# A change to a kernel

A Trainium2 kernel in raw Bass. Each change is traced through the code before it is run; then its result is given, and at the end why.

## The inputs

From the reference program:

~~~python
D_MODEL = 1024
BATCH = 1
SEQ = 256
DEPTH = 1
DEC_BATCH = 1
DEC_SEQ = 1024
PAST_LEN = 512
GRID_W = 64
HEAD_DIM = 64
ATTN_SCALE = HEAD_DIM ** -0.5
EPS = 1e-6
NA_HEADS = 8
NA_WIDTH = NA_HEADS * HEAD_DIM
NA_KH = 8
NA_KW = 16
NA_QCB = 16
NA_KCB = 32
NA_NCB = GRID_W // NA_QCB
WA_Q_HEADS = 8
WA_KV_HEADS = 2
WA_GROUP = WA_Q_HEADS // WA_KV_HEADS
WA_WIDTH = WA_Q_HEADS * HEAD_DIM
WA_KV_WIDTH = WA_KV_HEADS * HEAD_DIM
WINDOW = 128
WA_BLOCK = 128
ROPE_HALF = HEAD_DIM // 2
ROPE_BASE = 10000.0
IN_SPLITS = (NA_WIDTH, NA_WIDTH, NA_WIDTH, NA_WIDTH,
             WA_WIDTH, WA_KV_WIDTH, WA_KV_WIDTH, WA_WIDTH,
             D_MODEL, D_MODEL)
D_IN = 4 * NA_WIDTH + 2 * WA_WIDTH + 2 * WA_KV_WIDTH + 2 * D_MODEL
kernel_name = "hybrid_natten_swa_diffusion_step"
_drawn_inputs = setup_inputs
def setup_inputs(seed: int = 0) -> dict:
    key = jax.random.key(seed)
    ks = jax.random.split(key, 20)
    f32 = jnp.float32
    nrm = lambda k, shp, s: jax.random.normal(k, shp, f32) * s
    return {
        "x_prompt": nrm(ks[0], (BATCH, SEQ, D_MODEL), 1.0),
        "x_sample": nrm(ks[1], (DEC_BATCH, DEC_SEQ, D_MODEL), 1.0),
        "cache_a_k": nrm(ks[2], (DEC_BATCH, DEPTH, PAST_LEN, NA_HEADS, HEAD_DIM), 1.0),
        "cache_a_v": nrm(ks[3], (DEC_BATCH, DEPTH, PAST_LEN, NA_HEADS, HEAD_DIM), 1.0),
        "cache_b_k": nrm(ks[4], (DEC_BATCH, DEPTH, PAST_LEN, WA_KV_HEADS, HEAD_DIM), 1.0),
        "cache_b_v": nrm(ks[5], (DEC_BATCH, DEPTH, PAST_LEN, WA_KV_HEADS, HEAD_DIM), 1.0),
        "c": nrm(ks[6], (DEC_BATCH, D_MODEL), 1.0),
        "c_ctx": nrm(ks[7], (D_MODEL,), 1.0),
        "w_ada": nrm(ks[8], (DEPTH, D_MODEL, 3 * D_MODEL), D_MODEL ** -0.5),
        "b_ada": nrm(ks[9], (DEPTH, 3 * D_MODEL), 0.02),
        "w_in": nrm(ks[10], (DEPTH, D_MODEL, D_IN), D_MODEL ** -0.5),
        "rpb_a": nrm(ks[11], (DEPTH, NA_HEADS, 2 * NA_KH - 1, 2 * NA_KW - 1), 0.1),
        "sink_b": nrm(ks[12], (DEPTH, WA_Q_HEADS), 0.5),
        "w_br_a": nrm(ks[13], (DEPTH, NA_WIDTH, D_MODEL), NA_WIDTH ** -0.5),
        "w_br_b": nrm(ks[14], (DEPTH, WA_WIDTH, D_MODEL), WA_WIDTH ** -0.5),
        "w_out": nrm(ks[15], (DEPTH, D_MODEL, D_MODEL), D_MODEL ** -0.5),
        "final_norm_g": 1.0 + nrm(ks[16], (D_MODEL,), 0.02),
    }
def setup_inputs(seed=0):
    import zlib
    import numpy as np
    out = dict(_drawn_inputs(seed))
    spreads = {}
    factors = {'cache_a_k': 3.364,
     'cache_a_v': 3.015,
     'cache_b_k': 3.808,
     'cache_b_v': 3.406,
     'rpb_a': 64.0,
     'sink_b': 28.856,
     'final_norm_g': 8.197}
    for name, (base, spread) in spreads.items():
        noise = np.random.default_rng([zlib.crc32(name.encode()), seed]).standard_normal(out[name].shape)
        drawn = base * np.exp(spread * noise) if base else spread * noise
        out[name] = __import__('jax').numpy.asarray(drawn.astype(out[name].dtype))
    for name, factor in factors.items():
        out[name] = (out[name] * factor).astype(out[name].dtype)
    return out
~~~

## The kernel

This version passes the check below. Parts that the changes do not touch are left out, as marked.

~~~python
from contextlib import ExitStack
import numpy as np
import concourse.bass as bass
from concourse import mybir
F32 = mybir.dt.float32
F32R = mybir.dt.float32r
ALU = mybir.AluOpType
ACT = mybir.ActivationFunctionType
AX = mybir.AxisListType
P = 128
D = 1024
KD = D // P
LAT, PROMPT = 1024, 256
TOK = LAT + PROMPT
PAST = 512
HD = 64
GRID_W = 64
ROWS = LAT // GRID_W
NA_HEADS, NA_KH, NA_KW = 8, 8, 16
QR, QC = 8, 16
KR, KC = 12, 32
NCB = GRID_W // QC
KC0 = [min(max(j * QC - (KC - QC) // 2, 0), GRID_W - KC) for j in range(NCB)]
BIAS_TYPE = [0, 1, 1, 2]
TYPE_BLOCK = [0, 1, 3]
TYPE_OFF = [KC0[j] - j * QC for j in TYPE_BLOCK]
BR, BC = 16, 48
WINDOW = 128
NB = KR * KC
SW = PAST + NB
PAIRS = 4
EPS = 1e-6
QSCALE = -(HD ** -0.5)
BIG = 1e30
VH = 10
UNIT = 320
UNITS = TOK // UNIT
GROUPS = [(0, 512), (512, 512), (1024, 256)]
GATE_BLOCKS = 24
GPP = 3
STEPS = 10
CHUNKS = [1, 1] + [4] * 8
CHUNK0 = [sum(CHUNKS[:s]) for s in range(STEPS)]
NCHUNK = sum(CHUNKS)
def split_mm(eng, out, lhs, rhs, n_k, begun=None):
    for k in range(n_k):
        for i, (a, b) in enumerate(((0, 0), (0, 1), (1, 0))):
            mm = eng.matmul(out, lhs(a, k), rhs(b, k), start=(k == 0 and i == 0), stop=(k == n_k - 1 and i == 2))
            if begun is not None and k == 0 and i == 0:
                mm.then_inc(begun, 1)
    return mm
def split(eng, hi, lo, src, one, hi_sem, hi_value, lo_sem):
    eng.tensor_tensor(hi, src, one[:, :].to_broadcast(list(src.shape)), ALU.mult).then_inc(hi_sem, 1)
    eng.wait_ge(hi_sem, hi_value)
    eng.tensor_tensor(lo, src, hi.bitcast(F32), ALU.subtract).then_inc(lo_sem, 1)
def startup(nc, io, hm, ident, wv, wkb):
    with ExitStack() as ctx:
        def sb(name, shape, dt=F32):
            return ctx.enter_context(nc.sbuf_tensor(name, shape, dt))
        def ps(name, shape):
            return ctx.enter_context(nc.psum_tensor(name, shape, F32))
        def sem(name):
            return nc.alloc_semaphore(name=name)
        XG = [(0, 4), (4, 4), (8, 2)]
# ... lines 65 to 75 left out
        ss = sb("ss", [P, 12])
        rms = sb("rms", [P, 12])
        rstd = sb("rstd", [P, 12])
        epsc = sb("epsc", [P, 1])
        one = sb("one", [P, 1])
# ... lines 81 to 83 left out
        small_in, ident_in, kraw_in, eps_set = sem("small_in"), sem("ident_in"), sem("kraw_in"), sem("eps_set")
        x_in = [sem(f"x_in{g}") for g in range(3)]
        wada_in = [sem(f"wada_in{i}") for i in range(4)]
        vraw_in = [sem(f"vraw_in{i}") for i in range(2)]
        silu_done, wada_used, mod_row, mod_t, mod_c, mod_ready = (
            sem(n) for n in ("silu_done", "wada_used", "mod_row", "mod_t", "mod_c", "mod_ready"))
        sq_done, rms_done, rstd_done, xn_done, xt_done = (
            sem(n) for n in ("sq_done", "rms_done", "rstd_done", "xn_done", "xt_done"))
        h_done, hi_done, lo_done, v_hi, v_lo, k_hi, k_lo = (
            sem(n) for n in ("h_done", "hi_done", "lo_done", "v_hi", "v_lo", "k_hi", "k_lo"))
        block = ctx.enter_context(nc.Block())
# ... lines 95 to 124 left out
        def _(pool):
            pool.memset(epsc[:, :], EPS).then_inc(eps_set, 1)
            pool.memset(one[:, :], 1.0).then_inc(eps_set, 1)
            pool.wait_ge(eps_set, 2)
            for k in range(KD):
                pool.wait_ge(vraw_in[k % 2], 16 * (k // 2 + 1))
                split(pool, wv[:, 0, k, :], wv[:, 1, k, :], vraw[:, k % 2, :], one, v_hi, k + 1, v_lo)
            pool.wait_ge(kraw_in, 16)
            split(pool, wkb[:, 0, :], wkb[:, 1, :], kraw[:, :], one, k_hi, 1, k_lo)
# ... lines 134 to 163 left out
        def _(pe):
            pe.wait_ge(silu_done, 1)
            for i in range(2 * KD):
                k, half = i // 2, i % 2
                pe.wait_ge(wada_in[i % 4], 16 * (i // 4 + 1))
                for c in range(2):
                    mm = pe.matmul(mod_ps[0:2, 2 * half + c, :], scol[:, k, :], wada[:, i % 4, c * 512:(c + 1) * 512],
                                   start=(k == 0), stop=(k == KD - 1))
                mm.then_inc(wada_used, 1)
            pe.wait_ge(ident_in, 16)
            pe.wait_ge(mod_row, 1)
            for b in range(2 * KD):
                mm = pe.transpose(mod_ps[:, 0, 2 * b:2 * b + 2], modrow[0:2, b * P:(b + 1) * P], ident[0:2, 0:2])
            mm.then_inc(mod_t, 1)
            for i, (g, k) in enumerate(chunks):
                pe.wait_ge(xn_done, XG[g][0] + XG[g][1])
                if i >= 2:
                    pe.wait_ge(h_done, i - 1)
                for t in range(XG[g][1]):
                    mm = pe.transpose(t_ps[:, i % 2, t * P:(t + 1) * P], x[:, g % 2, t, k * P:(k + 1) * P], ident[:, :])
                mm.then_inc(xt_done, 1)
# ... lines 185 to 216 left out
def values(nc, io, hm, wv, wkb):
    with ExitStack() as ctx:
        def sb(name, shape, dt=F32):
            return ctx.enter_context(nc.sbuf_tensor(name, shape, dt))
        def ps(name, shape):
            return ctx.enter_context(nc.psum_tensor(name, shape, F32))
        def sem(name):
            return nc.alloc_semaphore(name=name)
# ... lines 225 to 235 left out
        small_in, table_in, silu_done = sem("v_small_in"), sem("v_table_in"), sem("v_silu")
        wg_in = [sem(f"wg_in{i}") for i in range(2)]
        wg_used, g_row, g_out = sem("wg_used"), sem("g_row"), sem("g_out")
        mm_done, v_hi, v_lo, v_copy = sem("v_mm"), sem("v_hi2"), sem("v_lo2"), sem("v_copy")
# ... lines 240 to 243 left out
        block = ctx.enter_context(nc.Block())
        TT = TOK // P
        NU = 2 * TT
        HW = VH * HD // 2
# ... lines 248 to 305 left out
        def _(act):
            act.wait_ge(small_in, 32)
            act.activation(gsc[:, :, :], gcc[:, :, :], ACT.Silu).then_inc(silu_done, 1)
            for u in range(NU):
                t, n = u // 2, u % 2
                act.wait_ge(mm_done, u + 1)
                if t >= 2 and n == 0:
                    act.wait_ge(v_out[t % 2], 16 * (t // 2))
                if t * P >= LAT:
                    act.activation(vout[:, t - LAT // P, n * HW:(n + 1) * HW], v_ps[:, u % 4, 0:HW], ACT.Copy
                                   ).then_inc(v_copy, 1)
                act.activation(vst[:, t % 2, 5 * n:5 * n + 5, 0:HD],
                               v_ps[:, u % 4, 0:HW].rearrange("p (h c) -> p h c", c=HD), ACT.Copy).then_inc(v_hi, 1)
            for g, (t0, n) in enumerate(GROUPS):
                act.wait_ge(mm_done, NU + g + 1)
                if g == 1:
                    act.wait_ge(k_lo, 1)
                if g == 2:
                    act.wait_ge(k_lo, 2)
                act.activation((rot if g == 2 else raw)[:, 0:n], v_ps[:, (NU + g) % 4, 0:n], ACT.Copy).then_inc(k_raw, 1)
        @block.gpsimd
        def _(pool):
            pool.wait_ge(table_in, 32)
            for g, (t0, n) in enumerate(GROUPS[:2]):
                pool.wait_ge(k_swp, g + 1)
                pool.tensor_tensor(swp[:, :], swp[:, :], sin[:, t0:t0 + n], ALU.mult).then_inc(k_sin, 1)
# ... lines 332 to 360 left out
def pairs(nc, io, hm, ident, branch):
    A = branch == "a"
    with ExitStack() as ctx:
        def sb(name, shape, dt=F32):
            return ctx.enter_context(nc.sbuf_tensor(f"{name}_{branch}", shape, dt))
        def ps(name, shape):
            return ctx.enter_context(nc.psum_tensor(f"{name}_{branch}", shape, F32))
        def sem(name):
            return nc.alloc_semaphore(name=f"{name}_{branch}")
        w = sb("w", [P, 3, 2, D], F32R)
        wraw = sb("wraw", [P, D])
# ... lines 372 to 376 left out
        CH = 2 if A else 1
# ... lines 378 to 385 left out
        one, qscale = sb("one", [P, 1]), sb("qscale", [P, 1])
# ... lines 387 to 410 left out
        PROJ = 2 if A else 1
        TILES = PROJ + GPP
        SLOT = [0, 1, 2, 0, 1] if A else [0, 1, 2, 1]
        NG = PROJ * 3
# ... lines 415 to 418 left out
        w_in, q_in = sem("w_in"), sem("q_in")
        craw_in, w_hi, w_lo = sem("craw_in"), sem("w_hi"), sem("w_lo")
        w_begun, w_scaled = sem("w_begun"), sem("w_scaled")
# ... lines 422 to 429 left out
        esk_done, den_done, r_done, p_done = sem("esk_done"), sem("den_done"), sem("r_done"), sem("p_done")
# ... lines 431 to 436 left out
        nsk_done, ones_set = sem("nsk_done"), sem("ones_set")
        block = ctx.enter_context(nc.Block())
        base = 0 if A else PAIRS
        def grid(ap, r0, nr, c0, ncol):
            return ap[..., 0:LAT].rearrange("p (r c) -> p r c", c=GRID_W)[:, r0:r0 + nr, c0:c0 + ncol]
# ... lines 442 to 707 left out
                def high(s, chunks):
                    for c in chunks:
                        n = CHUNK0[s] + c
                        cols = len(chunk_blocks(s)[c]) * P
                        act.wait_ge(t_done, p * NCHUNK + n + 1)
                        if c == 0:
                            act.wait_ge(pva_done, p * STEPS + s)
                        if c == 2:
                            act.wait_ge(pvb_done, p * (STEPS - 2) + s - 2)
                        act.activation(pt[:, 0, c * 512:c * 512 + cols], t_ps[:, n % 2, 0:cols], ACT.Copy
                                       ).then_inc(hi_done, 1)
# ... lines 719 to 829 left out
                def low(s, chunks):
                    for c in chunks:
                        n = CHUNK0[s] + c
                        cols = len(chunk_blocks(s)[c]) * P
                        dve.wait_ge(hi_done, p * NCHUNK + n + 1)
                        dve.tensor_tensor(pt[:, 1, c * 512:c * 512 + cols], t_ps[:, n % 2, 0:cols],
                                          pt[:, 0, c * 512:c * 512 + cols].bitcast(F32), ALU.subtract).then_inc(lo_done, 1)
# ... lines 837 to 918 left out
def merge(nc, io, mg):
    with ExitStack() as ctx:
        def sb(name, shape, dt=F32):
            return ctx.enter_context(nc.sbuf_tensor(f"{name}_m", shape, dt))
        def sem(name):
            return nc.alloc_semaphore(name=f"{name}_m")
        og = sb("og", [P, 2, KD, TOK], F32R)
        wraw = sb("wraw", [P, 2, D])
        w = sb("w", [P, 2, 2, D], F32R)
        gt = sb("gt", [P, 2, 2, 512])
        tp = sb("tp", [P, 2, 2, 512])
        one = sb("one", [P, 1])
        ones_set = sem("ones_set")
        ya = ctx.enter_context(nc.psum_tensor("ya", [P, 4, 512], F32))
        yb = ctx.enter_context(nc.psum_tensor("yb", [P, 4, 512], F32))
        wraw_in = [sem("wraw_in0"), sem("wraw_in1")]
        gt_in = [sem("gt_in0"), sem("gt_in1")]
        w_hi, w_lo, w_begun = sem("w_hi"), sem("w_lo"), sem("w_begun")
        act_done, prod, summed, hi, lo, y_done = (sem(n) for n in ("act", "prod", "summed", "hi", "lo", "y_done"))
        block = ctx.enter_context(nc.Block())
        PIECES = [(e, t0, n) for e in range(2) for t0, n in GROUPS]
        TURNS = KD // 2
        NP = 6 * TURNS
        @block.sync
        def _(sp):
            def load_w(jj, e):
                sp.wait_ge(w_lo, jj * 2)
                sp.dma_start(wraw[:, e, :], io["w_br"][jj * 2 + e]).then_inc(wraw_in[e], 16)
            with sp.Fori(0, TURNS) as b:
                for n, (e, t0, tn) in enumerate(PIECES):
                    if n < 2:
                        sp.wait_ge(prod, b * 6)
                    else:
                        sp.wait_ge(prod, b * 6 + n - 1)
                    sp.dma_start(gt[:, n % 2, 0, 0:tn], io["o_d"][b * 2 + e, :, t0:t0 + tn]).then_inc(gt_in[n % 2], 16)
                    sp.dma_start(gt[:, n % 2, 1, 0:tn], io["gates_d"][b * 2 + e, :, t0:t0 + tn]).then_inc(gt_in[n % 2], 16)
            with sp.Fori(0, TURNS) as jj:
                for n, (e, t0, tn) in enumerate(PIECES):
                    if n % 3 == 0:
                        load_w(jj, e)
                    if n < 2:
                        sp.wait_ge(prod, NP + jj * 12)
                    else:
                        sp.wait_ge(prod, NP + jj * 12 + 2 * (n - 1))
                    for which in range(2):
                        sp.dma_start(gt[:, n % 2, which, 0:tn],
                                     io["gates_d"][jj * 2 + (8 + 8 * which + e), :, t0:t0 + tn]).then_inc(gt_in[n % 2], 16)
        @block.scalar
        def _(act):
            with act.Fori(0, TURNS) as b:
                for n, (e, t0, tn) in enumerate(PIECES):
                    act.wait_ge(gt_in[n % 2], (b * 3 + n // 2 + 1) * 32)
                    act.activation(gt[:, n % 2, 1, 0:tn], gt[:, n % 2, 1, 0:tn], ACT.Silu).then_inc(act_done, 1)
            with act.Fori(0, TURNS) as jj:
                for n, (e, t0, tn) in enumerate(PIECES):
                    act.wait_ge(gt_in[n % 2], (jj * 3 + n // 2 + 1 + NP // 2) * 32)
                    act.activation(gt[:, n % 2, :, 0:tn], gt[:, n % 2, :, 0:tn], ACT.Sigmoid).then_inc(act_done, 1)
                    act.wait_ge(summed, jj * 6 + n + 1)
                    act.activation(mg[:, 0, jj * 2 + e, t0:t0 + tn], tp[:, n % 2, 0, 0:tn], ACT.Copy).then_inc(hi, 1)
        @block.gpsimd
        def _(pool):
            pool.memset(one[:, :], 1.0).then_inc(ones_set, 1)
            pool.wait_ge(ones_set, 1)
            with pool.Fori(0, TURNS) as b:
                for n, (e, t0, tn) in enumerate(PIECES):
                    pool.wait_ge(hi, b * 6 + n + 1)
                    pool.tensor_tensor(og[:, 1, b * 2 + e, t0:t0 + tn], tp[:, n % 2, 0, 0:tn],
                                       og[:, 0, b * 2 + e, t0:t0 + tn].bitcast(F32), ALU.subtract).then_inc(lo, 1)
            with pool.Fori(0, TURNS) as jj:
                for e in range(2):
                    pool.wait_ge(wraw_in[e], (jj + 1) * 16)
                    pool.wait_ge(w_begun, jj * 2 + e)
                    split(pool, w[:, e, 0, :], w[:, e, 1, :], wraw[:, e, :], one, w_hi, jj * 2 + e + 1, w_lo)
                for n, (e, t0, tn) in enumerate(PIECES):
                    pool.wait_ge(hi, NP + jj * 6 + n + 1)
                    pool.tensor_tensor(mg[:, 1, jj * 2 + e, t0:t0 + tn], tp[:, n % 2, 0, 0:tn],
                                       mg[:, 0, jj * 2 + e, t0:t0 + tn].bitcast(F32), ALU.subtract).then_inc(lo, 1)
        @block.tensor
        def _(pe):
            pe.wait_ge(lo, NP)
            with pe.Fori(0, TURNS) as jj:
                for n, (e, t0, tn) in enumerate(PIECES):
                    if n % 3 == 0:
                        pe.wait_ge(w_lo, jj * 2 + e + 1)
                    pe.wait_ge(prod, NP + jj * 12 + (2 * (n - 3) if n > 3 else 0))
                    for br, y in ((0, ya), (1, yb)):
                        split_mm(pe, y[:, n % 4, 0:tn], lambda a, k: w[:, e, a, (4 * br + k) * P:(4 * br + k + 1) * P],
                                 lambda b, k: og[:, b, 4 * br + k, t0:t0 + tn], 4,
                                 w_begun if n % 3 == 0 and br == 0 else None).then_inc(y_done, 1)
        @block.vector
        def _(dve):
            with dve.Fori(0, TURNS) as b:
                for n, (e, t0, tn) in enumerate(PIECES):
                    dve.wait_ge(act_done, b * 6 + n + 1)
                    if n < 2:
                        dve.wait_ge(lo, b * 6)
                    else:
                        dve.wait_ge(lo, b * 6 + n - 1)
                    dve.tensor_tensor(tp[:, n % 2, 0, 0:tn], gt[:, n % 2, 0, 0:tn], gt[:, n % 2, 1, 0:tn], ALU.mult
                                      ).then_inc(prod, 1)
                    dve.wait_ge(prod, b * 6 + n + 1)
                    dve.tensor_copy(og[:, 0, b * 2 + e, t0:t0 + tn], tp[:, n % 2, 0, 0:tn]).then_inc(hi, 1)
            with dve.Fori(0, TURNS) as jj:
                for n, (e, t0, tn) in enumerate(PIECES):
                    dve.wait_ge(act_done, NP + jj * 6 + n + 1)
                    dve.wait_ge(y_done, (jj * 6 + n) * 2 + 2)
                    if n < 2:
                        dve.wait_ge(lo, NP + jj * 6)
                    else:
                        dve.wait_ge(lo, NP + jj * 6 + n - 1)
                    for br, y in ((0, ya), (1, yb)):
                        dve.tensor_tensor(tp[:, n % 2, br, 0:tn], y[:, n % 4, 0:tn], gt[:, n % 2, br, 0:tn], ALU.mult
                                          ).then_inc(prod, 1)
                    dve.wait_ge(prod, NP + (jj * 6 + n) * 2 + 2)
                    dve.tensor_tensor(tp[:, n % 2, 0, 0:tn], tp[:, n % 2, 0, 0:tn], tp[:, n % 2, 1, 0:tn], ALU.add
                                      ).then_inc(summed, 1)
def output(nc, io, mg):
    with ExitStack() as ctx:
        def sb(name, shape, dt=F32):
            return ctx.enter_context(nc.sbuf_tensor(f"{name}_o", shape, dt))
        def sem(name):
            return nc.alloc_semaphore(name=f"{name}_o")
        wraw = sb("wraw", [P, 2, D])
        w = sb("w", [P, 2, KD, D], F32R)
        x = sb("x", [P, 2, D])
        y = sb("y", [P, 2, D])
        gate = sb("gate", [P, 2 * D])
        gain = sb("gain", [P, D])
        sq = sb("sq", [P, D])
        ss, rms, rstd = sb("ss", [P, 2]), sb("rms", [P, 2]), sb("rstd", [P, 2])
        epsc = sb("eps", [P, 1])
        y_ps = ctx.enter_context(nc.psum_tensor("y_ps", [P, 4, D], F32))
        wraw_in = [sem("wraw_in0"), sem("wraw_in1")]
        x_in = [sem("x_in0"), sem("x_in1")]
        y_out = [sem("y_out0"), sem("y_out1")]
        rows_in, eps_set, w_hi, w_lo, mm_done, gated, res, sq_done, rms_done, r_done, y_done = (
            sem(n) for n in ("rows_in", "eps_set", "w_hi", "w_lo", "mm", "gated", "res", "sq", "rms", "r", "y"))
        block = ctx.enter_context(nc.Block())
        TT = TOK // P
        TURNS = TT // 2
        @block.sync
        def _(sp):
            for k in range(KD):
                if k >= 2:
                    sp.wait_ge(w_lo, k - 1)
                sp.dma_start(wraw[:, k % 2, :], io["w_out"][:, k, :]).then_inc(wraw_in[k % 2], 16)
            sp.dma_start(gate[:, :], io["gate_d"].rearrange("a b -> (a b)").rearrange("(o n) -> o n", o=1).to_broadcast([P, 2 * D])
                         ).then_inc(rows_in, 16)
            sp.dma_start(gain[:, :], io["gain"].to_broadcast([P, D])).then_inc(rows_in, 16)
            with sp.Fori(0, TURNS) as i:
                for e in range(2):
                    sp.wait_ge(res, i * 2)
                    sp.dma_start(x[:, e, :], io["x"][bass.ds(i * 256 + e * P, P), :]).then_inc(x_in[e], 16)
                for e in range(2):
                    sp.wait_ge(y_done, i * 2 + e + 1)
                    sp.dma_start(io["y"][bass.ds(i * 256 + e * P, P), :], y[:, e, :]).then_inc(y_out[e], 16)
            sp.wait_ge(y_out[0], TURNS * 16)
            sp.wait_ge(y_out[1], TURNS * 16)
        @block.gpsimd
        def _(pool):
            pool.memset(epsc[:, :], EPS).then_inc(eps_set, 1)
            with pool.Fori(0, TURNS) as i:
                for e in range(2):
                    pool.wait_ge(x_in[e], (i + 1) * 16)
                    pool.wait_ge(gated, i * 2 + e + 1)
                    pool.tensor_tensor(y[:, e, :], y[:, e, :], x[:, e, :], ALU.add).then_inc(res, 1)
        @block.tensor
        def _(pe):
            for t in range(TT):
                if t == 0:
                    pe.wait_ge(w_lo, KD)
                if t >= 4:
                    pe.wait_ge(gated, t - 3)
                for n in range(2):
                    mm = split_mm(pe, y_ps[:, t % 4, n * 512:(n + 1) * 512], lambda a, k: mg[:, a, k, t * P:(t + 1) * P],
                                  lambda b, k: w[:, b, k, n * 512:(n + 1) * 512], KD)
                mm.then_inc(mm_done, 1)
        @block.scalar
        def _(act):
            for k in range(KD):
                act.wait_ge(wraw_in[k % 2], 16 * (k // 2 + 1))
                act.activation(w[:, 0, k, :], wraw[:, k % 2, :], ACT.Copy).then_inc(w_hi, 1)
            act.wait_ge(eps_set, 1)
            with act.Fori(0, TURNS) as i:
                for e in range(2):
                    act.wait_ge(res, i * 2 + e + 1)
                    act.wait_ge(r_done, i * 2)
                    act.activation(sq[:, :], y[:, e, :], ACT.Square, accum_out=ss[:, e:e + 1]).then_inc(sq_done, 1)
                    act.wait_ge(sq_done, i * 2 + e + 1)
                    act.activation(rms[:, e:e + 1], ss[:, e:e + 1], ACT.Sqrt, bias=epsc[:, 0:1], scale=1.0 / D
                                   ).then_inc(rms_done, 1)
        @block.vector
        def _(dve):
            for k in range(KD):
                dve.wait_ge(w_hi, k + 1)
                dve.tensor_tensor(w[:, 1, k, :], wraw[:, k % 2, :], w[:, 0, k, :].bitcast(F32), ALU.subtract
                                  ).then_inc(w_lo, 1)
            dve.wait_ge(rows_in, 32)
            with dve.Fori(0, TURNS) as i:
                for e in range(2):
                    dve.wait_ge(mm_done, i * 2 + e + 1)
                    dve.wait_ge(y_out[e], i * 16)
                    dve.tensor_tensor(y[:, e, :], y_ps[:, bass.ds((i % 2) * 2 + e, 1), :].rearrange("p a b -> p (a b)"),
                                      gate[:, bass.ds((i // 4) * D, D)], ALU.mult).then_inc(gated, 1)
                for e in range(2):
                    dve.wait_ge(rms_done, i * 2 + e + 1)
                    dve.reciprocal(rstd[:, e:e + 1], rms[:, e:e + 1]).then_inc(r_done, 1)
                    dve.wait_ge(r_done, i * 2 + e + 1)
                    dve.scalar_tensor_tensor(out=y[:, e, :], in0=y[:, e, :], scalar=rstd[:, e:e + 1], in1=gain[:, :],
                                             op0=ALU.mult, op1=ALU.mult).then_inc(y_done, 1)
def build(nc, io):
    before = nc.snapshot_sems()
    with ExitStack() as ctx:
        hm = ctx.enter_context(nc.sbuf_tensor("h", [P, 2, KD, TOK], F32R))
        ident = ctx.enter_context(nc.sbuf_tensor("ident_sb", [P, P], F32))
        with ExitStack() as first:
            wv = first.enter_context(nc.sbuf_tensor("wv", [P, 2, KD, VH * HD], F32R))
            wkb = first.enter_context(nc.sbuf_tensor("wkb", [P, 2, D], F32R))
# ... lines 1137 to 1142 left out
    with ExitStack() as ctx:
        mg = ctx.enter_context(nc.sbuf_tensor("mg", [P, 2, KD, TOK], F32R))
        merge(nc, io, mg)
        output(nc, io, mg)
def constants():
# ... lines 1148 to 1163 left out
    half = HD // 2
# ... lines 1165 to 1169 left out
    c["cos"] = np.tile(np.concatenate([cos, cos], 1).reshape(HD, LAT), (2, 1))
    c["sin"] = np.tile(np.concatenate([-sin, sin], 1).reshape(HD, LAT), (2, 1))
# ... lines 1172 to 1202 left out
SCRATCH = {"v_d": [TOK, VH * 2 * HD], "kb_d": [2, 2, HD, TOK], "gates_d": [GATE_BLOCKS, P, TOK],
           "o_d": [KD, P, TOK], "gate_d": [2, D]}
OUTS = {"y": [TOK, D], "new_ak": [PAIRS, P, PROMPT], "new_av": [PROMPT, 8 * HD], "new_bk": [P, PROMPT],
        "new_bv": [PROMPT, 2 * HD]}
def kernel(**inputs):
# ... lines 1208 to 1211 left out
    io = {}
    for name, a in arrays.items():
        io[name[3:]] = nc.dram_tensor(name, list(a.shape), mybir.dt.from_np(a.dtype), kind="ExternalInput").ap()
    for name, shape in SCRATCH.items():
        io[name] = nc.dram_tensor(name, shape, F32, kind="Internal").ap()
    for name, shape in OUTS.items():
        io[name] = nc.dram_tensor(name, shape, F32, kind="ExternalOutput").ap()
# ... lines 1219 to 1226 left out
~~~

## The check

Each version is built for the chip and then run in the instruction-level simulator with its race detector on. The run must end, and the outputs must be finite and agree with the reference within bounds. A version can fail by a data race, a semaphore race, a deadlock, NaN or inf, wrong values, a read of memory that it has not written, or a refusal by the build. The simulator fills memory that was never written with NaN and refuses most reads of bytes that still belong to an earlier tile. The race detector takes semaphore waits and drains, with what follows from them, as order. Queue order serves between TensorE's matmuls and transposes, except in the row-tile case below; on another engine it does not order a compute instruction's write after an earlier compute instruction's read, whatever the distance. It also counts as data races, when nothing orders them, two engines on one PSUM bank and 32-partition quadrant, reads included; two matmuls from different row tiles of one tiling mode into one bank and quadrant; and two Pool instructions in which different Q7 cores both read or both write the same 16 partitions, the cores being counted from each operand's start partition. A wait on an engine's compute instruction covers its earlier compute instructions. Most reads of SBUF or PSUM bytes last written under another tensor's name are refused, padding included.

## Change 1, to the kernel above

~~~diff
--- before.py
+++ after.py
@@ -916,216 +916,279 @@
                     if s > 0:
                         low(s - 1, range(2, CHUNKS[s - 1]))
                 add_halves(STEPS - 1)
-def merge(nc, io, mg):
+def finish(nc, io):
     with ExitStack() as ctx:
         def sb(name, shape, dt=F32):
-            return ctx.enter_context(nc.sbuf_tensor(f"{name}_m", shape, dt))
+            return ctx.enter_context(nc.sbuf_tensor(f"{name}_f", shape, dt))
         def sem(name):
-            return nc.alloc_semaphore(name=f"{name}_m")
-        og = sb("og", [P, 2, KD, TOK], F32R)
-        wraw = sb("wraw", [P, 2, D])
-        w = sb("w", [P, 2, 2, D], F32R)
-        gt = sb("gt", [P, 2, 2, 512])
-        tp = sb("tp", [P, 2, 2, 512])
-        one = sb("one", [P, 1])
-        ones_set = sem("ones_set")
-        ya = ctx.enter_context(nc.psum_tensor("ya", [P, 4, 512], F32))
-        yb = ctx.enter_context(nc.psum_tensor("yb", [P, 4, 512], F32))
-        wraw_in = [sem("wraw_in0"), sem("wraw_in1")]
-        gt_in = [sem("gt_in0"), sem("gt_in1")]
-        w_hi, w_lo, w_begun = sem("w_hi"), sem("w_lo"), sem("w_begun")
-        act_done, prod, summed, hi, lo, y_done = (sem(n) for n in ("act", "prod", "summed", "hi", "lo", "y_done"))
+            return nc.alloc_semaphore(name=f"{name}_f")
+        CT = 256
+        CHUNKS_ = TOK // CT
+        PIECES = 4
+        GSLOTS = 4
+        wb = sb("wb", [P, 2, KD, D], F32R)
+        wo = sb("wo", [P, 2, KD, D], F32R)
+        og = sb("og", [P, 2, KD, CT], F32R)
+        oz = sb("oz", [P, 2, 2, 2, CT])
+        gt = sb("gt", [P, GSLOTS, 2, CT])
+        tp = sb("tp", [P, 2, 2, CT])
+        mg = sb("mg", [P, 2, KD, CT], F32R)
+        x, y = sb("x", [P, 2, D]), sb("y", [P, 2, D])
+        gate, gain = sb("gate", [P, D]), sb("gain", [P, D])
+        ss, rms, rstd = sb("ss", [P, 2]), sb("rms", [P, 2]), sb("rstd", [P, 2])
+        epsc = sb("eps", [P, 1])
+        b_ps = ctx.enter_context(nc.psum_tensor("b_ps", [P, 2, 2, 512], F32))
+        y_ps = ctx.enter_context(nc.psum_tensor("y_ps", [P, 2, D], F32))
+        w_in = [sem(f"w_in{s}") for s in range(4)]
+        w_hi, w_lo_dve, w_lo_pool = sem("w_hi"), sem("w_lo_dve"), sem("w_lo_pool")
+        oz_in = [sem("oz_in0"), sem("oz_in1")]
+        silu_done, og_prod, og_hi, og_lo = (sem(n) for n in ("silu", "og_prod", "og_hi", "og_lo"))
+        gt_in = [sem(f"gt_in{s}") for s in range(GSLOTS)]
+        sig_done, b_done, b_prod, summed, mg_hi, mg_lo = (
+            sem(n) for n in ("sig", "b_done", "b_prod", "summed", "mg_hi", "mg_lo"))
+        x_in, y_out = [sem("x_in0"), sem("x_in1")], [sem("y_out0"), sem("y_out1")]
+        gate_in, gain_in, eps_set = sem("gate_in"), sem("gain_in"), sem("eps_set")
+        y_mm, gated, res, sq_done, rms_done, r_done, y_done = (
+            sem(n) for n in ("y_mm", "gated", "res", "sq", "rms", "r", "y"))
         block = ctx.enter_context(nc.Block())
-        PIECES = [(e, t0, n) for e in range(2) for t0, n in GROUPS]
-        TURNS = KD // 2
-        NP = 6 * TURNS
+        WT = 2 * KD
+        DVE_TILES = [m for m in range(WT) if m < KD or m % 2 == 0]
+        POOL_TILES = [m for m in range(WT) if m not in DVE_TILES]
+        AHEAD = 3
+        EXTRA = [[3], [4], [5], [6, 8], [7, 9], [10, 11], [12, 13], [14, 15]]
+        def raw_w(m):
+            return (x, y)[m % 4 // 2][:, m % 2, :]
+        def parts(m):
+            w = wb if m < KD else wo
+            return w[:, 0, m % KD, :], w[:, 1, m % KD, :]
+        def wait_split(eng, m):
+            if m in DVE_TILES:
+                eng.wait_ge(w_lo_dve, DVE_TILES.index(m) + 1)
+            else:
+                eng.wait_ge(w_lo_pool, POOL_TILES.index(m) + 1)
+        def turns(eng, body):
+            body(0, True, False)
+            with eng.Fori(1, CHUNKS_ - 1) as i:
+                body(i, False, False)
+            body(CHUNKS_ - 1, False, True)
         @block.sync
         def _(sp):
-            def load_w(jj, e):
-                sp.wait_ge(w_lo, jj * 2)
-                sp.dma_start(wraw[:, e, :], io["w_br"][jj * 2 + e]).then_inc(wraw_in[e], 16)
-            with sp.Fori(0, TURNS) as b:
-                for n, (e, t0, tn) in enumerate(PIECES):
-                    if n < 2:
-                        sp.wait_ge(prod, b * 6)
+            def load_w(m):
+                if m >= 4:
+                    wait_split(sp, m - 4)
+                src = io["w_br"][m] if m < KD else io["w_out"][:, m - KD, :]
+                sp.dma_start(raw_w(m), src).then_inc(w_in[m % 4], 16)
+            def load_oz(i, n):
+                tok = bass.ds(i * CT, CT)
+                srcs = [io[d][2 * n:2 * n + 2, :, tok].rearrange("b p t -> p b t") for d in ("o_d", "gates_d")]
+                if not (isinstance(i, int) and i == 0 and n < 2):
+                    sp.wait_ge(og_lo, i * PIECES + n - 1)
+                for which in range(2):
+                    sp.dma_start(oz[:, n % 2, which, :, :], srcs[which]).then_inc(oz_in[n % 2], 16)
+            def load_gt(i, j):
+                src = io["gates_d"][8:24, :, bass.ds(i * CT, CT)].rearrange("(w j) p t -> j p w t", w=2)[j]
+                if not (isinstance(i, int) and i == 0 and j < GSLOTS):
+                    sp.wait_ge(b_prod, i * 2 * KD + 2 * (j - GSLOTS + 1))
+                sp.dma_start(gt[:, j % GSLOTS, :, :], src).then_inc(gt_in[j % GSLOTS], 16)
+            load_oz(0, 0)
+            load_oz(0, 1)
+            load_w(0)
+            load_w(1)
+            load_oz(0, 2)
+            load_oz(0, 3)
+            for j in range(GSLOTS):
+                load_gt(0, j)
+                load_w(j + 2)
+            def body(i, first, last):
+                for j in range(GSLOTS, KD):
+                    if first:
+                        load_w(2 * j - 2)
+                        load_w(2 * j - 1)
+                    load_gt(i, j)
+                if first:
+                    load_w(WT - 2)
+                    load_w(WT - 1)
+                    sp.dma_start(gain[:, :], io["gain"].to_broadcast([P, D])).then_inc(gain_in, 16)
+                if not last:
+                    load_oz(i + 1, 0)
+                    load_oz(i + 1, 1)
+                for e in range(2):
+                    src = io["x"][bass.ds(i * CT + e * P, P), :]
+                    if first:
+                        wait_split(sp, WT - 1 - e)
+                        wait_split(sp, WT - 3 - e)
                     else:
-                        sp.wait_ge(prod, b * 6 + n - 1)
-                    sp.dma_start(gt[:, n % 2, 0, 0:tn], io["o_d"][b * 2 + e, :, t0:t0 + tn]).then_inc(gt_in[n % 2], 16)
-                    sp.dma_start(gt[:, n % 2, 1, 0:tn], io["gates_d"][b * 2 + e, :, t0:t0 + tn]).then_inc(gt_in[n % 2], 16)
-            with sp.Fori(0, TURNS) as jj:
-                for n, (e, t0, tn) in enumerate(PIECES):
-                    if n % 3 == 0:
-                        load_w(jj, e)
-                    if n < 2:
-                        sp.wait_ge(prod, NP + jj * 12)
-                    else:
-                        sp.wait_ge(prod, NP + jj * 12 + 2 * (n - 1))
-                    for which in range(2):
-                        sp.dma_start(gt[:, n % 2, which, 0:tn],
-                                     io["gates_d"][jj * 2 + (8 + 8 * which + e), :, t0:t0 + tn]).then_inc(gt_in[n % 2], 16)
+                        sp.wait_ge(sq_done, i * 2 + e - 1)
+                    sp.dma_start(x[:, e, :], src).then_inc(x_in[e], 16)
+                stream = io["gate_d"][bass.ds(i // (LAT // CT), 1), :].to_broadcast([P, D])
+                if not first:
+                    sp.wait_ge(gated, i * 4)
+                sp.dma_start(gate[:, :], stream).then_inc(gate_in, 16)
+                if not last:
+                    load_oz(i + 1, 2)
+                    load_oz(i + 1, 3)
+                    for j in range(GSLOTS):
+                        load_gt(i + 1, j)
+                for e in range(2):
+                    dst = io["y"][bass.ds(i * CT + e * P, P), :]
+                    sp.wait_ge(y_done, i * 2 + e + 1)
+                    sp.dma_start(dst, y[:, e, :]).then_inc(y_out[e], 16)
+            turns(sp, body)
+            sp.wait_ge(y_out[0], CHUNKS_ * 16)
+            sp.wait_ge(y_out[1], CHUNKS_ * 16)
         @block.scalar
         def _(act):
-            with act.Fori(0, TURNS) as b:
-                for n, (e, t0, tn) in enumerate(PIECES):
-                    act.wait_ge(gt_in[n % 2], (b * 3 + n // 2 + 1) * 32)
-                    act.activation(gt[:, n % 2, 1, 0:tn], gt[:, n % 2, 1, 0:tn], ACT.Silu).then_inc(act_done, 1)
-            with act.Fori(0, TURNS) as jj:
-                for n, (e, t0, tn) in enumerate(PIECES):
-                    act.wait_ge(gt_in[n % 2], (jj * 3 + n // 2 + 1 + NP // 2) * 32)
-                    act.activation(gt[:, n % 2, :, 0:tn], gt[:, n % 2, :, 0:tn], ACT.Sigmoid).then_inc(act_done, 1)
-                    act.wait_ge(summed, jj * 6 + n + 1)
-                    act.activation(mg[:, 0, jj * 2 + e, t0:t0 + tn], tp[:, n % 2, 0, 0:tn], ACT.Copy).then_inc(hi, 1)
+            def silu(i, n):
+                act.wait_ge(oz_in[n % 2], (i * (PIECES // 2) + n // 2 + 1) * 32)
+                act.activation(oz[:, n % 2, 1, :, :], oz[:, n % 2, 1, :, :], ACT.Silu).then_inc(silu_done, 1)
+            def high(m):
+                act.wait_ge(w_in[m % 4], (m // 4 + 1) * 16)
+                act.activation(parts(m)[0], raw_w(m), ACT.Copy).then_inc(w_hi, 1)
+            def sigmoid(i, j):
+                act.wait_ge(gt_in[j % GSLOTS], (i * (KD // GSLOTS) + j // GSLOTS + 1) * 16)
+                act.activation(gt[:, j % GSLOTS, :, :], gt[:, j % GSLOTS, :, :], ACT.Sigmoid).then_inc(sig_done, 1)
+            silu(0, 0)
+            silu(0, 1)
+            high(0)
+            silu(0, 2)
+            silu(0, 3)
+            high(1)
+            high(2)
+            act.wait_ge(eps_set, 1)
+            def body(i, first, last):
+                sigmoid(i, 0)
+                for j in range(KD):
+                    if j + 1 < KD:
+                        sigmoid(i, j + 1)
+                    act.wait_ge(summed, i * KD + j + 1)
+                    act.activation(mg[:, 0, j, :], tp[:, j % 2, 0, :], ACT.Copy).then_inc(mg_hi, 1)
+                    if first:
+                        for m in EXTRA[j]:
+                            high(m)
+                if not last:
+                    for n in range(PIECES):
+                        silu(i + 1, n)
+                for e in range(2):
+                    act.wait_ge(res, i * 4 + 2 * e + 2)
+                    act.activation(x[:, e, :], y[:, e, :], ACT.Square, accum_out=ss[:, e:e + 1]).then_inc(sq_done, 1)
+                    act.wait_ge(sq_done, i * 2 + e + 1)
+                    if not first:
+                        act.wait_ge(r_done, i * 2 + e - 1)
+                    act.activation(rms[:, e:e + 1], ss[:, e:e + 1], ACT.Sqrt, bias=epsc[:, 0:1], scale=1.0 / D
+                                   ).then_inc(rms_done, 1)
+            turns(act, body)
         @block.gpsimd
         def _(pool):
-            pool.memset(one[:, :], 1.0).then_inc(ones_set, 1)
-            pool.wait_ge(ones_set, 1)
-            with pool.Fori(0, TURNS) as b:
-                for n, (e, t0, tn) in enumerate(PIECES):
-                    pool.wait_ge(hi, b * 6 + n + 1)
-                    pool.tensor_tensor(og[:, 1, b * 2 + e, t0:t0 + tn], tp[:, n % 2, 0, 0:tn],
-                                       og[:, 0, b * 2 + e, t0:t0 + tn].bitcast(F32), ALU.subtract).then_inc(lo, 1)
-            with pool.Fori(0, TURNS) as jj:
-                for e in range(2):
-                    pool.wait_ge(wraw_in[e], (jj + 1) * 16)
-                    pool.wait_ge(w_begun, jj * 2 + e)
-                    split(pool, w[:, e, 0, :], w[:, e, 1, :], wraw[:, e, :], one, w_hi, jj * 2 + e + 1, w_lo)
-                for n, (e, t0, tn) in enumerate(PIECES):
-                    pool.wait_ge(hi, NP + jj * 6 + n + 1)
-                    pool.tensor_tensor(mg[:, 1, jj * 2 + e, t0:t0 + tn], tp[:, n % 2, 0, 0:tn],
-                                       mg[:, 0, jj * 2 + e, t0:t0 + tn].bitcast(F32), ALU.subtract).then_inc(lo, 1)
+            def og_low(i, n):
+                pool.wait_ge(og_hi, i * PIECES + n + 1)
+                pool.tensor_tensor(og[:, 1, 2 * n:2 * n + 2, :], oz[:, n % 2, 0, :, :],
+                                   og[:, 0, 2 * n:2 * n + 2, :].bitcast(F32), ALU.subtract).then_inc(og_lo, 1)
+            pool.memset(epsc[:, :], EPS).then_inc(eps_set, 1)
+            for n in range(PIECES):
+                og_low(0, n)
+            def body(i, first, last):
+                for j in range(KD):
+                    pool.wait_ge(b_prod, (i * KD + j) * 2 + 2)
+                    pool.tensor_tensor(tp[:, j % 2, 0, :], tp[:, j % 2, 0, :], tp[:, j % 2, 1, :], ALU.add
+                                       ).then_inc(summed, 1)
+                    pool.wait_ge(mg_hi, i * KD + j + 1)
+                    pool.tensor_tensor(mg[:, 1, j, :], tp[:, j % 2, 0, :], mg[:, 0, j, :].bitcast(F32), ALU.subtract
+                                       ).then_inc(mg_lo, 1)
+                    if first:
+                        for m in EXTRA[j]:
+                            if m in POOL_TILES:
+                                pool.wait_ge(w_hi, m + 1)
+                                hi, lo = parts(m)
+                                pool.tensor_tensor(lo, raw_w(m), hi.bitcast(F32), ALU.subtract).then_inc(w_lo_pool, 1)
+                if not last:
+                    for n in range(PIECES):
+                        og_low(i + 1, n)
+            turns(pool, body)
         @block.tensor
         def _(pe):
-            pe.wait_ge(lo, NP)
-            with pe.Fori(0, TURNS) as jj:
-                for n, (e, t0, tn) in enumerate(PIECES):
-                    if n % 3 == 0:
-                        pe.wait_ge(w_lo, jj * 2 + e + 1)
-                    pe.wait_ge(prod, NP + jj * 12 + (2 * (n - 3) if n > 3 else 0))
-                    for br, y in ((0, ya), (1, yb)):
-                        split_mm(pe, y[:, n % 4, 0:tn], lambda a, k: w[:, e, a, (4 * br + k) * P:(4 * br + k + 1) * P],
-                                 lambda b, k: og[:, b, 4 * br + k, t0:t0 + tn], 4,
-                                 w_begun if n % 3 == 0 and br == 0 else None).then_inc(y_done, 1)
+            def body(i, first, last):
+                for j in range(KD):
+                    if first:
+                        wait_split(pe, j)
+                    for br in range(2):
+                        if j == 0:
+                            pe.wait_ge(og_lo, i * PIECES + 2 * br + 2)
+                        if not (first and j < 2):
+                            pe.wait_ge(b_prod, 2 * (i * KD + j - 2) + br + 1)
+                        split_mm(pe, b_ps[:, j % 2, br, 0:CT],
+                                 lambda a, k: wb[:, a, j, (4 * br + k) * P:(4 * br + k + 1) * P],
+                                 lambda b, k: og[:, b, 4 * br + k, :], 4).then_inc(b_done, 1)
+                for e in range(2):
+                    for n in range(2):
+                        if not first:
+                            pe.wait_ge(gated, i * 4 + 2 * e + n - 3)
+                        for k in range(KD):
+                            if e == 0 and n == 0:
+                                pe.wait_ge(mg_lo, i * KD + k + 1)
+                                if first:
+                                    wait_split(pe, KD + k)
+                            for q, (a, b) in enumerate(((0, 0), (0, 1), (1, 0))):
+                                mm = pe.matmul(y_ps[:, e, n * 512:(n + 1) * 512], mg[:, a, k, e * P:(e + 1) * P],
+                                               wo[:, b, k, n * 512:(n + 1) * 512],
+                                               start=(k == 0 and q == 0), stop=(k == KD - 1 and q == 2))
+                        mm.then_inc(y_mm, 1)
+            turns(pe, body)
         @block.vector
         def _(dve):
-            with dve.Fori(0, TURNS) as b:
-                for n, (e, t0, tn) in enumerate(PIECES):
-                    dve.wait_ge(act_done, b * 6 + n + 1)
-                    if n < 2:
-                        dve.wait_ge(lo, b * 6)
-                    else:
-                        dve.wait_ge(lo, b * 6 + n - 1)
-                    dve.tensor_tensor(tp[:, n % 2, 0, 0:tn], gt[:, n % 2, 0, 0:tn], gt[:, n % 2, 1, 0:tn], ALU.mult
-                                      ).then_inc(prod, 1)
-                    dve.wait_ge(prod, b * 6 + n + 1)
-                    dve.tensor_copy(og[:, 0, b * 2 + e, t0:t0 + tn], tp[:, n % 2, 0, 0:tn]).then_inc(hi, 1)
-            with dve.Fori(0, TURNS) as jj:
-                for n, (e, t0, tn) in enumerate(PIECES):
-                    dve.wait_ge(act_done, NP + jj * 6 + n + 1)
-                    dve.wait_ge(y_done, (jj * 6 + n) * 2 + 2)
-                    if n < 2:
-                        dve.wait_ge(lo, NP + jj * 6)
-                    else:
-                        dve.wait_ge(lo, NP + jj * 6 + n - 1)
-                    for br, y in ((0, ya), (1, yb)):
-                        dve.tensor_tensor(tp[:, n % 2, br, 0:tn], y[:, n % 4, 0:tn], gt[:, n % 2, br, 0:tn], ALU.mult
-                                          ).then_inc(prod, 1)
-                    dve.wait_ge(prod, NP + (jj * 6 + n) * 2 + 2)
-                    dve.tensor_tensor(tp[:, n % 2, 0, 0:tn], tp[:, n % 2, 0, 0:tn], tp[:, n % 2, 1, 0:tn], ALU.add
-                                      ).then_inc(summed, 1)
-def output(nc, io, mg):
-    with ExitStack() as ctx:
-        def sb(name, shape, dt=F32):
-            return ctx.enter_context(nc.sbuf_tensor(f"{name}_o", shape, dt))
-        def sem(name):
-            return nc.alloc_semaphore(name=f"{name}_o")
-        wraw = sb("wraw", [P, 2, D])
-        w = sb("w", [P, 2, KD, D], F32R)
-        x = sb("x", [P, 2, D])
-        y = sb("y", [P, 2, D])
-        gate = sb("gate", [P, 2 * D])
-        gain = sb("gain", [P, D])
-        sq = sb("sq", [P, D])
-        ss, rms, rstd = sb("ss", [P, 2]), sb("rms", [P, 2]), sb("rstd", [P, 2])
-        epsc = sb("eps", [P, 1])
-        y_ps = ctx.enter_context(nc.psum_tensor("y_ps", [P, 4, D], F32))
-        wraw_in = [sem("wraw_in0"), sem("wraw_in1")]
-        x_in = [sem("x_in0"), sem("x_in1")]
-        y_out = [sem("y_out0"), sem("y_out1")]
-        rows_in, eps_set, w_hi, w_lo, mm_done, gated, res, sq_done, rms_done, r_done, y_done = (
-            sem(n) for n in ("rows_in", "eps_set", "w_hi", "w_lo", "mm", "gated", "res", "sq", "rms", "r", "y"))
-        block = ctx.enter_context(nc.Block())
-        TT = TOK // P
-        TURNS = TT // 2
-        @block.sync
-        def _(sp):
-            for k in range(KD):
-                if k >= 2:
-                    sp.wait_ge(w_lo, k - 1)
-                sp.dma_start(wraw[:, k % 2, :], io["w_out"][:, k, :]).then_inc(wraw_in[k % 2], 16)
-            sp.dma_start(gate[:, :], io["gate_d"].rearrange("a b -> (a b)").rearrange("(o n) -> o n", o=1).to_broadcast([P, 2 * D])
-                         ).then_inc(rows_in, 16)
-            sp.dma_start(gain[:, :], io["gain"].to_broadcast([P, D])).then_inc(rows_in, 16)
-            with sp.Fori(0, TURNS) as i:
+            def gate_o(i, n):
+                dve.wait_ge(silu_done, i * PIECES + n + 1)
+                dve.tensor_tensor(oz[:, n % 2, 0, :, :], oz[:, n % 2, 0, :, :], oz[:, n % 2, 1, :, :], ALU.mult
+                                  ).then_inc(og_prod, 1)
+                dve.wait_ge(og_prod, i * PIECES + n + 1)
+                if n == 0 and not (isinstance(i, int) and i == 0):
+                    dve.wait_ge(b_done, i * 2 * KD)
+                dve.tensor_copy(og[:, 0, 2 * n:2 * n + 2, :], oz[:, n % 2, 0, :, :]).then_inc(og_hi, 1)
+            def low(m):
+                dve.wait_ge(w_hi, m + 1)
+                hi, lo = parts(m)
+                dve.tensor_tensor(lo, raw_w(m), hi.bitcast(F32), ALU.subtract).then_inc(w_lo_dve, 1)
+            gate_o(0, 0)
+            gate_o(0, 1)
+            low(0)
+            gate_o(0, 2)
+            gate_o(0, 3)
+            low(1)
+            low(2)
+            def body(i, first, last):
+                for j in range(KD):
+                    dve.wait_ge(sig_done, i * KD + j + 1)
+                    if not (first and j < 2):
+                        dve.wait_ge(mg_lo, i * KD + j - 1)
+                    for br in range(2):
+                        dve.wait_ge(b_done, (i * KD + j) * 2 + br + 1)
+                        dve.tensor_tensor(tp[:, j % 2, br, :], b_ps[:, j % 2, br, 0:CT], gt[:, j % GSLOTS, br, :], ALU.mult
+                                          ).then_inc(b_prod, 1)
+                    if first:
+                        for m in EXTRA[j]:
+                            if m in DVE_TILES:
+                                low(m)
+                if not last:
+                    for n in range(PIECES):
+                        gate_o(i + 1, n)
+                if first:
+                    dve.wait_ge(gain_in, 16)
+                dve.wait_ge(gate_in, (i + 1) * 16)
                 for e in range(2):
-                    sp.wait_ge(res, i * 2)
-                    sp.dma_start(x[:, e, :], io["x"][bass.ds(i * 256 + e * P, P), :]).then_inc(x_in[e], 16)
-                for e in range(2):
-                    sp.wait_ge(y_done, i * 2 + e + 1)
-                    sp.dma_start(io["y"][bass.ds(i * 256 + e * P, P), :], y[:, e, :]).then_inc(y_out[e], 16)
-            sp.wait_ge(y_out[0], TURNS * 16)
-            sp.wait_ge(y_out[1], TURNS * 16)
-        @block.gpsimd
-        def _(pool):
-            pool.memset(epsc[:, :], EPS).then_inc(eps_set, 1)
-            with pool.Fori(0, TURNS) as i:
-                for e in range(2):
-                    pool.wait_ge(x_in[e], (i + 1) * 16)
-                    pool.wait_ge(gated, i * 2 + e + 1)
-                    pool.tensor_tensor(y[:, e, :], y[:, e, :], x[:, e, :], ALU.add).then_inc(res, 1)
-        @block.tensor
-        def _(pe):
-            for t in range(TT):
-                if t == 0:
-                    pe.wait_ge(w_lo, KD)
-                if t >= 4:
-                    pe.wait_ge(gated, t - 3)
-                for n in range(2):
-                    mm = split_mm(pe, y_ps[:, t % 4, n * 512:(n + 1) * 512], lambda a, k: mg[:, a, k, t * P:(t + 1) * P],
-                                  lambda b, k: w[:, b, k, n * 512:(n + 1) * 512], KD)
-                mm.then_inc(mm_done, 1)
-        @block.scalar
-        def _(act):
-            for k in range(KD):
-                act.wait_ge(wraw_in[k % 2], 16 * (k // 2 + 1))
-                act.activation(w[:, 0, k, :], wraw[:, k % 2, :], ACT.Copy).then_inc(w_hi, 1)
-            act.wait_ge(eps_set, 1)
-            with act.Fori(0, TURNS) as i:
-                for e in range(2):
-                    act.wait_ge(res, i * 2 + e + 1)
-                    act.wait_ge(r_done, i * 2)
-                    act.activation(sq[:, :], y[:, e, :], ACT.Square, accum_out=ss[:, e:e + 1]).then_inc(sq_done, 1)
-                    act.wait_ge(sq_done, i * 2 + e + 1)
-                    act.activation(rms[:, e:e + 1], ss[:, e:e + 1], ACT.Sqrt, bias=epsc[:, 0:1], scale=1.0 / D
-                                   ).then_inc(rms_done, 1)
-        @block.vector
-        def _(dve):
-            for k in range(KD):
-                dve.wait_ge(w_hi, k + 1)
-                dve.tensor_tensor(w[:, 1, k, :], wraw[:, k % 2, :], w[:, 0, k, :].bitcast(F32), ALU.subtract
-                                  ).then_inc(w_lo, 1)
-            dve.wait_ge(rows_in, 32)
-            with dve.Fori(0, TURNS) as i:
-                for e in range(2):
-                    dve.wait_ge(mm_done, i * 2 + e + 1)
-                    dve.wait_ge(y_out[e], i * 16)
-                    dve.tensor_tensor(y[:, e, :], y_ps[:, bass.ds((i % 2) * 2 + e, 1), :].rearrange("p a b -> p (a b)"),
-                                      gate[:, bass.ds((i // 4) * D, D)], ALU.mult).then_inc(gated, 1)
-                for e in range(2):
+                    dve.wait_ge(x_in[e], (i + 1) * 16)
+                    if not first:
+                        dve.wait_ge(y_out[e], i * 16)
+                    for n in range(2):
+                        half = slice(n * 512, (n + 1) * 512)
+                        dve.wait_ge(y_mm, i * 4 + 2 * e + n + 1)
+                        dve.tensor_tensor(y[:, e, half], y_ps[:, e, half], gate[:, half], ALU.mult).then_inc(gated, 1)
+                        dve.wait_ge(gated, i * 4 + 2 * e + n + 1)
+                        dve.tensor_tensor(y[:, e, half], y[:, e, half], x[:, e, half], ALU.add).then_inc(res, 1)
                     dve.wait_ge(rms_done, i * 2 + e + 1)
                     dve.reciprocal(rstd[:, e:e + 1], rms[:, e:e + 1]).then_inc(r_done, 1)
                     dve.wait_ge(r_done, i * 2 + e + 1)
                     dve.scalar_tensor_tensor(out=y[:, e, :], in0=y[:, e, :], scalar=rstd[:, e:e + 1], in1=gain[:, :],
                                              op0=ALU.mult, op1=ALU.mult).then_inc(y_done, 1)
+            turns(dve, body)
 def build(nc, io):
     before = nc.snapshot_sems()
     with ExitStack() as ctx:
@@ -1140,10 +1203,7 @@
         nc.clear_and_free_semaphores(nc.allocated_since(before))
         nc.all_engine_barrier()
         pairs(nc, io, hm, ident, "b")
-    with ExitStack() as ctx:
-        mg = ctx.enter_context(nc.sbuf_tensor("mg", [P, 2, KD, TOK], F32R))
-        merge(nc, io, mg)
-        output(nc, io, mg)
+    finish(nc, io)
 def constants():
     c = {"ident": np.eye(P, dtype=np.float32)}
     qr, qc = np.arange(P) // QC, np.arange(P) % QC
~~~

### Trace

1. The diff, in order.
- `merge` and `output` become one `finish`, working on 256-token chunks. New tensors are wb, wo, og, oz, gt, tp, mg, x, y, gate, gain, three small statistics and eps.
- PSUM: `b_ps` [P,2,2,512] and `y_ps` [P,2,D]. About 37 semaphores.
- Helpers: `raw_w`, `parts`, `wait_split` and `turns`, plus the tables `DVE_TILES`, `POOL_TILES` and `EXTRA`.
- sync loads weights into x and y as staging, and loads oz, gt, gate and x.
- scalar does silu, `high(m)`, sigmoid, the mg high part, Square and Sqrt.
- gpsimd does the og low part, the branch sum, the mg low part and the odd tiles of `wo`.
- tensor does the branch products, then the output product. vector does gating, `low(m)` and the final norm.
- `build` drops the full-size mg and calls `finish`.

2. Does it fit in SBUF? wb 65536, wo 65536, og 16384, oz 8192, gt 8192, tp 4096, mg 16384, x and y 16384, gate and gain 8192. The sum is 208896 bytes, plus 28 bytes of small tensors (128 if each is padded to 32). The Trainium skill's SBUF page leaves about 208 KiB = 212992 on trn2. hm and ident are released with their `with`. It fits. PSUM is 4 + 4 banks, exactly 8, and each (slot, br) of `b_ps` is its own bank.

3. oz ring. Slot n%2, two DMAs of 16 per load. `silu(0,0)` waits for 32 and `silu(0,2)` for 64. `load_oz(0,2)` waits `og_lo >= 1`, which is piece 0 finished. `load_oz(1,0)` waits for 3, which is piece 2 finished, the previous user of slot 0. For i=4, n=3 the wait is 18, piece index 17. The full increment is awaited before the next load on the slot, so the DMA page's warning about two transfers sharing a semaphore is met. Closed.

4. gt ring. `load_gt(0,4)` waits `b_prod >= 2`, both products of j=0. `load_gt(i,j)` waits i*16+2(j-3), matching the user four tiles earlier. The sigmoid wait is (i*2+j//4+1)*16, and each slot is loaded twice per chunk. The source index gives 8+j and 16+j, equal to the old `8 + 8 * which`. Closed.

5. b_ps and tp. PE at j=2 waits `b_prod >= 1`, then 2, one per branch bank. DVE at j=2 waits `mg_lo >= 1` before writing tp slot 0; Pool's low part follows `mg_hi`, so ACT's read is covered too. og: PE waits `og_lo` 2 and then 4, which chains through `og_hi`. Closed for chunk 0.

6. Weight tiles. Tile numbers are turned into semaphore counts: `low(m)` waits `w_hi >= m + 1`, and `wait_split` uses `DVE_TILES.index(m) + 1`. Both assume issue in ascending m. Is the issue order ascending?
- ACT issues high(0), high(1), high(2), then `EXTRA` per j: `[3], [4], [5], [6, 8], [7, 9], [10, 11], ...`.
- So the order on ACT is 0,1,2,3,4,5,6,8,7,9,10,...
- Tile 8 makes the eighth increment of `w_hi`, and tile 7 the ninth.
- DVE order is 0,1,2,3,4,5,6,8,7,10,12,14, while `DVE_TILES` lists 7 before 8.

The assumption is broken at 7 and 8. It remains to see whether this only pairs counts wrongly or stops the machine.

7. Run of chunk 0 up to that point.
- After the prologue, `w_hi` = 3 and `w_lo_dve` = 3. j=0 handles tile 3, j=1 tile 4, j=2 tile 5. At the end of j=2 both can be 6.
- sync: `load_w(4)` and `load_w(5)` wait for splits 0 and 1. `load_w(6)` and `load_w(7)` wait for `w_lo_dve` 3 and 4. `load_gt(0,4)` waits for `b_prod` 2. `load_w(8)` and `load_w(9)` wait for 5 and 6, both reached. `load_gt(0,5)` waits for `b_prod` 4, reached.
- PE at j=3 waits `w_lo_dve >= 4`, given by tile 3 after DVE's j=0. DVE forms the j=3 products, `b_prod` = 8. Pool sums and `summed` = 4.
- ACT at j=3 runs sigmoid(4), passes `summed >= 4`, and runs high(6): `w_hi` = 7. high(8) waits `w_in[0] >= 48`, loads 0, 4 and 8, which arrived: `w_hi` = 8.
- ACT enters j=4: sigmoid(5), then `act.wait_ge(summed, 5)`. Only after it come the copy and high(7).
- DVE at j=3 runs low(6) with `w_hi >= 7`, giving `w_lo_dve` = 7. Then low(8) executes `dve.wait_ge(w_hi, 9)`, while `w_hi` is 8.

8. Can anything else raise `w_hi` to 9? The only increments are in `high`. The next is high(7) on ACT, behind `summed >= 5`.
- `summed` 5 comes from Pool at j=4, which waits `b_prod >= (0*8+4)*2+2` = 10.
- `b_prod` 9 and 10 come from DVE at j=4, behind low(8) in its own program.

The cycle is DVE low(8) → ACT high(7) → Pool sum 4 → DVE products of j=4 → DVE low(8). No timing opens it, since every wait is an absolute count and each engine's stream keeps its order.

9. The other engines at that moment. PE may compute j=4 and j=5 (b_prod 8 suffices for j=5), then at j=6 waits `b_prod >= 9`. sync passes `load_w(10)` (`w_lo_dve >= 7`) and stops at `load_w(11)`, `wait_split(7)` needing 8. Nobody outside the cycle can help.

10. Is there a race before the stop? Staging slots: each `load_w(m)` up to 10 follows the split of m-4, because tiles 0 to 6 are in order on both engines. The split waits on the high part, so ACT's read is covered. The DVE products read gt after `sig_done` and PSUM after `b_done`. epsc is set under `eps_set` before ACT passes. The mg and wo bytes written so far have no readers yet. Nothing unordered appears.

11. Later places, briefly. y as staging is overwritten by gating in chunk 0 only after `x_in[e]`. For e=0 the sync waits cover tiles 15 and 13, and for e=1 tiles 14 and 12. The `y_mm` waits require `wait_split(KD + k)` on PE for all `wo` tiles, so tile 14 is covered before y slot 0 is written. `gate`, x and y reuse in later chunks is never reached.

12. Weighing. Space, banks and the rings close. The swapped order of tiles 7 and 8 in `EXTRA`, against counts in ascending order, would also let a wait for tile 7 be met by tile 8. That mispairing comes after the stop. The certain and earliest event, on every schedule, is the cycle at DVE's `low(8)` in the first chunk. The forecast is a deadlock.

Verdict before the run: it deadlocks (chance of passing: 3 in 100).

### Result

The version deadlocked.

~~~text
DeadlockException: Deadlock detected!
simulate(): machine quiescent with 65 timeline(s) still parked — deadlock:
  core 0 I-6043: parked on SemWait { wait: SyncWait { sync_type: semaphore, id: 156, ant_name: Some("w_lo_dve_f"), wait_mode: sem_ge_imm, wait_value: Some(8), wait_reg: None }, receive_overhead_ns: 0 }
  core 0 I-6301: parked on SemWait { wait: SyncWait { sync_type: semaphore, id: 171, ant_name: Some("summed_f"), wait_mode: sem_ge_imm, wait_value: Some(5), wait_reg: None }, receive_overhead_ns: 8 }
  core 0 I-6519: parked on SemWait { wait: SyncWait { sync_type: semaphore, id: 170, ant_name: Some("b_prod_f"), wait_mode: sem_ge_imm, wait_value: Some(10), wait_reg: None }, receive_overhead_ns: 35 }
[cut]
~~~

## Trying a fix

Steps 6 to 8 found this: `summed` 5 is ACT before high(7), `b_prod` 10 Pool at j=4, and `w_lo_dve` 8 `load_w(11)`, as in step 9. DVE's `w_hi` 9 is likely in the cut part. A repair must issue tiles ascending; `EXTRA` sets that order.

~~~diff
--- before.py
+++ after.py
@@ -956,5 +956,5 @@
         POOL_TILES = [m for m in range(WT) if m not in DVE_TILES]
         AHEAD = 3
-        EXTRA = [[3], [4], [5], [6, 8], [7, 9], [10, 11], [12, 13], [14, 15]]
+        EXTRA = [[3], [4], [5], [6, 7], [8, 9], [10, 11], [12, 13], [14, 15]]
         def raw_w(m):
             return (x, y)[m % 4 // 2][:, m % 2, :]
~~~

Tiles 6 and 7 load before `load_gt(0,4)`, so ACT reaches high(7) at j=3 and low(7) passes with `w_hi` 8. Tiles 8 and 9 load before `load_gt(0,5)`. The x[:,0] load waits for tile 15, whose Pool split follows `b_prod` 16 and thus low(12). Later chunks, never run before, recount cleanly; an unseen race there or a numeric slip is the remaining risk. Chance of passing: 88 in 100.

The patched version passed the check.

The run confirms that ascending order in `EXTRA` removes the deadlock and that later chunks run cleanly in the simulator; the patched version was not run on a chip. It cures the fault, adds no wait, and gives up only the alternation of tiles 6 to 9. "A repair must issue tiles ascending" is too strong: counts taken from each tile's place in the issue order would also serve.

## Why change 1 failed

The deciding rule comes from the code: a count used as a tile index needs issue in index order. Before the change, `output` looped over `range(KD)` on ACT and on DVE, so `k + 1` always meant tile k.

A chip would hang too, since absolute semaphore waits form the cycle and the Trainium skill's TensorE page gives ScalarE, VectorE and GpSimdE strict FIFO queues. That is not run.

The trace in hindsight. The forecast was right and by the real cause; steps 6 to 8 decided it. Recounted, the 208896 bytes and 37 semaphores agree with the code.

Step 10 is false in "The mg and wo bytes written so far have no readers yet": Pool reads `mg[:, 0, j, :]` for j = 0 to 3, ordered by its wait on `mg_hi`. Step 11 names tile 12 only under e=1, but that tile was staged in `x[:, 0, :]`, which the load for e=0 overwrites: the wait for tile 15 covers it, because Pool reaches that tile only after DVE's last products, which follow `low(12)`.

The mispaired wait for tile 7 named in step 12 is gone from the patched version, whose tiles ascend. No step rested on left-out lines.

To carry over. When a table reorders work whose waits compute a semaphore count from the item's index, list the issue order on each engine and check that the n-th increment belongs to the n-th item. Then see whether the increment still missing sits behind a wait that depends on the waiter.
